# A change to a kernel

A Trainium2 kernel in Tile. Each change is traced through the code before it is run; then its result is given, and at the end why.

## The inputs

From the reference program:

~~~python
D_MODEL = 1024
BATCH = 1
SEQ = 512
DEPTH = 1
DEC_BATCH = 1
DEC_SEQ = 256
PAST_LEN = 128
RWKV_HEADS = 8
RWKV_HEAD_DIM = 64
RWKV_WIDTH = RWKV_HEADS * RWKV_HEAD_DIM
DECAY_LORA = 64
ICLR_LORA = 64
GATE_LORA = 128
RET_HEADS = 4
RET_HEAD_DIM = 128
RET_WIDTH = RET_HEADS * RET_HEAD_DIM
RET_CHUNK = 128
ROPE_BASE = 10000.0
D_FF = 2816
RWKV_COLS = 3 * RWKV_WIDTH + DECAY_LORA + ICLR_LORA + GATE_LORA
RET_COLS = 4 * RET_WIDTH
IN_COLS = RWKV_COLS + RET_COLS + 2 * D_MODEL
ALPHA = (2.0 * DEPTH) ** 0.25
BETA = (8.0 * DEPTH) ** -0.25
LN_EPS = 1e-5
RWKV_GN_EPS = 64e-5
RET_GN_EPS = 1e-6
F32 = jnp.float32
kernel_name = 'hybrid_rwkv7_retention_macaron_encoder'
_first_inputs = setup_inputs
_narrow_inputs = setup_inputs
~~~

The reference program's inputs, by name, type and shape:

~~~text
x_prompt: float32 [1, 512, 1024]
x_sample: float32 [1, 256, 1024]
ffn1_up: float32 [1, 1024, 5632]
ffn1_down: float32 [1, 2816, 1024]
ln1_g: float32 [1, 1024]
ln1_b: float32 [1, 1024]
w_in: float32 [1, 1024, 5888]
shift_prev: float32 [1, 1792]
shift_next: float32 [1, 1792]
rwkv_w0: float32 [1, 2, 512]
rwkv_w2: float32 [1, 2, 64, 512]
rwkv_a0: float32 [1, 2, 512]
rwkv_a2: float32 [1, 2, 64, 512]
rwkv_g2: float32 [1, 128, 512]
rwkv_k_k: float32 [1, 512]
rwkv_k_a: float32 [1, 512]
rwkv_r_k: float32 [1, 8, 64]
rwkv_lnx_g: float32 [1, 512]
rwkv_lnx_b: float32 [1, 512]
w_branch_a: float32 [1, 512, 1024]
w_branch_b: float32 [1, 512, 1024]
w_out: float32 [1, 1024, 1024]
ln2_g: float32 [1, 1024]
ln2_b: float32 [1, 1024]
ffn2_up: float32 [1, 1024, 5632]
ffn2_down: float32 [1, 2816, 1024]
ln3_g: float32 [1, 1024]
ln3_b: float32 [1, 1024]
~~~

## The kernel

This version passes the check below.

~~~python
from contextlib import ExitStack
import numpy as np
import concourse.bass as bass
import concourse.tile as tile
from concourse import mybir
F32 = mybir.dt.float32
F32R = mybir.dt.float32r
BF16 = mybir.dt.bfloat16
AF = mybir.ActivationFunctionType
ALU = mybir.AluOpType
AX = mybir.AxisListType
PSUM = bass.MemoryType.PSUM
DRAM = bass.MemoryType.DRAM
P = 128
D = 1024
KT = D // P
TP, TS = 512, 256
T = TP + TS
SEGS = ((0, TP), (TP, T))
FF = 2816
NF = FF // P
W = 512
NFT = W // P
NH = 64
C = 64
NC = T // C
RH = 4
ALPHA = 2.0 ** 0.25
LN_EPS = 1e-5
KAPPA = float(np.exp(-0.5))
RET_OFF = 384
RET_W = RET_OFF + TP
V_LN = {1: 0, 2: 16, 3: 32}
V_SP, V_SN, V_W0, V_A0 = 48, 62, 76, 84
V_KK, V_KA, V_RK, V_LG, V_LB = 92, 96, 100, 104, 108
NV = 112
class Builder:
    def __init__(self, ctx, tc, I, O, dbg=None):
        self.tc, self.nc, self.I, self.O, self.dbg = tc, tc.nc, I, O, dbg or {}
        self.const = ctx.enter_context(tc.tile_pool(name="const", bufs=1))
        self.wp = ctx.enter_context(tc.tile_pool(name="wp", bufs=2))
        self.xp = ctx.enter_context(tc.tile_pool(name="xp", bufs=8))
        self.dram = ctx.enter_context(tc.tile_pool(name="dr", bufs=1, space=DRAM))
        self.bp = None
        self.n = 0
    def nm(self, s):
        self.n += 1
        return f"{s}{self.n}"
    def psum(self, ctx, **bufs):
        self.pb = bufs
        self.ps = ctx.enter_context(self.tc.tile_pool(name=self.nm("ps"), bufs=1, space=PSUM))
    def pool(self, ctx, name, bufs):
        return ctx.enter_context(self.tc.tile_pool(name=self.nm(name), bufs=bufs))
    def b3(self, s, pool=None):
        return (pool or self.bp).tile([P, T], F32, tag="b3", name=self.nm(s))
    def mmps(self):
        return self.ps.tile([P, T], F32, tag="mm", name=self.nm("mm"), bufs=self.pb["mm"])
    def bank(self, tag="pc"):
        return self.ps.tile([P, 512], F32, tag=tag, name=self.nm(tag), bufs=self.pb[tag])
    def small(self, w, x):
        out = []
        for a, b in SEGS:
            ps = self.bank()[:, :b - a]
            self.nc.tensor.matmul(ps, w, x[:, a:b], start=True, stop=True)
            out.append((a, b, ps))
        return out
    def dump(self, key, ap, dst=None):
        if key in self.dbg:
            self.nc.sync.dma_start(self.dbg[key] if dst is None else dst(self.dbg[key]), ap)
    def load(self, name, shape, pool=None):
        t = (pool or self.const).tile(shape, F32, name=self.nm(name))
        self.nc.sync.dma_start(t, self.I[name])
        return t
    def consts(self):
        nc = self.nc
        self.vec = vec = self.load("vec", [P, NV])
        self.eps = self.const.tile([P, 4], F32, name="eps")
        for i, v in enumerate((4 * LN_EPS, LN_EPS, 64e-5, 1e-6)):
            nc.vector.memset(self.eps[:, i:i + 1], v)
        self.ones = self.const.tile([P, P], F32, name="ones")
        nc.vector.memset(self.ones, 1.0 / D)
        self.onesd = self.const.tile([P, P], F32, name="onesd")
        nc.vector.memset(self.onesd, 1.0 / P)
        self.ident = self.load("ident", [P, P])
        self.bones = self.load("bones", [P, P])
        self.bmean = self.const.tile([P, P], F32, name="bmean")
        nc.scalar.mul(self.bmean, self.bones, 1.0 / NH)
        self.mask = self.load("mask", [P, 1, 2, C])
        self.flip = self.load("flip", [C, C])
        self.vm = self.const.tile([P, 14], F32, name="vm")
        nc.vector.tensor_tensor(out=self.vm, in0=vec[:, V_SP:V_SP + 14], in1=vec[:, V_SN:V_SN + 14], op=ALU.add)
        nc.vector.tensor_scalar(self.vm, self.vm, -1.0, 1.0, ALU.mult, ALU.add)
        self.ka1 = self.const.tile([P, 4], F32, name="ka1")
        nc.vector.tensor_scalar(self.ka1, vec[:, V_KA:V_KA + 4], -1.0, 1.0, ALU.mult, ALU.add)
        self.ka2 = self.const.tile([P, 4], F32, name="ka2")
        nc.vector.tensor_scalar(self.ka2, self.ka1, 2.0, None, ALU.mult)
    def vcol(self, i):
        return self.vec[:, i:i + 1]
    def wtile(self, src, dims):
        nc = self.nc
        n = dims[0] * dims[1]
        raw = self.wp.tile([P, D], F32, tag="wr", name=self.nm("wr"))[:, :n]
        hi = self.wp.tile([P, D], F32R, tag="wh", name=self.nm("wh"))[:, :n]
        lo = self.wp.tile([P, D], F32R, tag="wl", name=self.nm("wl"))[:, :n]
        nc.sync.dma_start(raw.rearrange("p (a b) -> p a b", b=dims[1]), src)
        nc.scalar.copy(hi, raw)
        nc.vector.tensor_tensor(out=lo, in0=raw, in1=hi.bitcast(F32), op=ALU.subtract)
        return tuple(t.rearrange("p (a b) -> p a b", b=dims[1]) for t in (hi, lo))
    def split(self, src, hi, lo):
        self.nc.scalar.copy(hi, src)
        self.nc.vector.tensor_tensor(out=lo, in0=src, in1=hi.bitcast(F32), op=ALU.subtract)
    def mm3(self, ps, wt, xs, segs=SEGS):
        wh, wl = wt
        n = len(xs)
        for k, (xh, xl) in enumerate(xs):
            for i, (w, x) in enumerate(((wh, xh), (wh, xl), (wl, xh))):
                for a, b in segs:
                    o = ps[a, b] if isinstance(ps, dict) else ps[:, a:b]
                    self.nc.tensor.matmul(o, w[:, k], x[:, a:b], start=(k == 0 and i == 0),
                                          stop=(k == n - 1 and i == 2))
    def mmf(self, ps, w, x, segs=SEGS):
        for a, b in segs:
            self.nc.tensor.matmul(ps[:, a:b], w, x[:, a:b], start=True, stop=True)
    def proj(self, i):
        ps = self.mmps()
        self.mm3(ps, self.wtile(self.I["w_in"][i], (KT, P)), self.xs)
        return ps
    def xpair(self):
        h = self.xp.tile([P, T], F32R, tag="xh", name=self.nm("xh"))
        l = self.xp.tile([P, T], F32R, tag="xl", name=self.nm("xl"))
        return h, l
    def rsqrt(self, p, eps, o, t):
        nc = self.nc
        nc.scalar.activation(o, p, AF.Ln, bias=eps)
        nc.scalar.activation(o, o, AF.Exp, scale=-0.5)
        nc.vector.tensor_tensor(out=t, in0=o, in1=o, op=ALU.mult)
        nc.vector.scalar_tensor_tensor(out=t, in0=p, scalar=eps, in1=t, op0=ALU.add, op1=ALU.mult)
        nc.vector.scalar_tensor_tensor(out=o, in0=t, scalar=3.0, in1=o, op0=ALU.subtract, op1=ALU.mult)
    def layer_norm(self, pool, z, idx, eps_i, xs, seg, out=None):
        nc = self.nc
        g0 = V_LN[idx]
        a, b = seg
        n = b - a
        t2 = lambda s: pool.tile([P, TP], F32, tag="ln" + s, name=self.nm("ln"))[:, :n]
        acc, rs, tmp = t2("a"), t2("r"), t2("t")
        nc.vector.tensor_tensor(out=acc, in0=z[0][:, a:b], in1=z[1][:, a:b], op=ALU.add)
        for k in range(2, KT):
            nc.vector.tensor_tensor(out=acc, in0=acc, in1=z[k][:, a:b], op=ALU.add)
        mean = self.bank()[:, :n]
        nc.tensor.matmul(mean, self.ones, acc, start=True, stop=True)
        acc2 = t2("a")
        for k in range(KT):
            nc.vector.tensor_tensor(out=z[k][:, a:b], in0=z[k][:, a:b], in1=mean, op=ALU.subtract)
            dst = t2("s") if k else acc2
            nc.scalar.activation(dst, z[k][:, a:b], AF.Square)
            if k:
                nc.vector.tensor_tensor(out=acc2, in0=acc2, in1=dst, op=ALU.add)
        var = self.bank()[:, :n]
        nc.tensor.matmul(var, self.ones, acc2, start=True, stop=True)
        self.rsqrt(var, self.eps[:, eps_i:eps_i + 1], rs, tmp)
        for k in range(KT):
            zk = z[k][:, a:b]
            nc.vector.scalar_tensor_tensor(out=zk, in0=zk, scalar=-0.5, in1=rs, op0=ALU.mult, op1=ALU.mult)
            nc.scalar.activation(zk, zk, AF.Identity, bias=self.vcol(g0 + 8 + k), scale=self.vcol(g0 + k))
            if xs is not None:
                self.split(zk, xs[k][0][:, a:b], xs[k][1][:, a:b])
            if out is not None:
                nc.sync.dma_start(out[:, k, a:b], zk)
    def ffn(self, z, xs, up, down, after):
        nc = self.nc
        chunks, j = [], 0
        for n in (8, 7, 7):
            chunks.append(list(range(j, j + n)))
            j += n
        with ExitStack() as ctx:
            hp = self.pool(ctx, "hp", 9)
            hs = {}
            def do_up(j):
                pg = self.mmps()
                self.mm3(pg, self.wtile(up[j, :, 0], (KT, P)), xs)
                s = self.b3("s")
                nc.scalar.activation(s, pg, AF.Silu)
                pu = self.mmps()
                self.mm3(pu, self.wtile(up[j, :, 1], (KT, P)), xs)
                nc.vector.tensor_tensor(out=s, in0=s, in1=pu, op=ALU.mult)
                h = hp.tile([P, T], F32R, tag="hh", name=self.nm("hh"))
                l = hp.tile([P, T], F32R, tag="hl", name=self.nm("hl"))
                self.split(s, h, l)
                hs[j] = (h, l)
            def do_down(ci, segs=SEGS):
                ch = chunks[ci]
                a, b = segs[0][0], segs[-1][1]
                for n in range(KT):
                    ps = self.mmps()
                    self.mm3(ps, self.wtile(down[n, :, ch[0]:ch[-1] + 1], (len(ch), P)), [hs[j] for j in ch], segs)
                    if ci == 0:
                        nc.vector.scalar_tensor_tensor(out=z[n], in0=z[n], scalar=2.0 * ALPHA, in1=ps,
                                                       op0=ALU.mult, op1=ALU.add)
                    else:
                        nc.vector.tensor_tensor(out=z[n][:, a:b], in0=z[n][:, a:b], in1=ps[:, a:b], op=ALU.add)
            for ci, ch in enumerate(chunks):
                for q, j in enumerate(ch):
                    do_up(j)
                    if q == 0 and ci:
                        do_down(ci - 1)
            for seg in SEGS:
                do_down(len(chunks) - 1, (seg,))
                after(seg)
    def rope(self, ps, hi, lo):
        nc = self.nc
        sw, t = self.b3("sw", self.rb), self.b3("rt", self.rb)
        nc.scalar.copy(sw[0:NH], ps[NH:P])
        nc.scalar.copy(sw[NH:P], ps[0:NH])
        for a, b in SEGS:
            nc.vector.tensor_tensor(out=t[:, a:b], in0=ps[:, a:b], in1=self.cos[:, :b - a], op=ALU.mult)
            nc.vector.tensor_tensor(out=sw[:, a:b], in0=sw[:, a:b], in1=self.sin[:, :b - a], op=ALU.mult)
        nc.vector.tensor_tensor(out=t, in0=t, in1=sw, op=ALU.add)
        self.split(t, hi, lo)
    def ret_pools(self, ctx):
        rp = self.rp = self.pool(ctx, "rp", 1)
        self.rb = self.pool(ctx, "rb", 3)
        self.cos = self.load("cos", [P, TP], rp)
        self.sin = self.load("sin", [P, TP], rp)
    def ret_values(self, hp):
        nc, I, rp = self.nc, self.I, self.rp
        vh = rp.tile([P, 6, 256], F32R, tag="vh", name=self.nm("vh"))
        vl = rp.tile([P, 6, 256], F32R, tag="vl", name=self.nm("vl"))
        pv = []
        ws = []
        for kh in range(2):
            i = 22 + 2 * hp
            src = I["w_in"][i:i + 2, :, 4 * kh:4 * kh + 4].rearrange("w p k c -> p w k c")
            raw = self.wp.tile([P, 2, 4, P], F32, tag="wr", name=self.nm("wr"))
            wh = self.wp.tile([P, 2, 4, P], F32R, tag="wh", name=self.nm("wh"))
            wl = self.wp.tile([P, 2, 4, P], F32R, tag="wl", name=self.nm("wl"))
            for w in range(2):
                nc.sync.dma_start(raw[:, w], src[:, w])
            self.split(raw, wh, wl)
            ws.append((wh, wl))
        for tt in range(6):
            if tt % 3 == 0:
                pv.append(self.mmps())
            dst = pv[tt // 3][:, (tt % 3) * 256:(tt % 3) * 256 + 256]
            ts = slice(tt * P, tt * P + P)
            for k in range(KT):
                xh, xl = self.xs[k]
                wh, wl = ws[k // 4]
                for q, (x, w) in enumerate(((xh, wh), (xh, wl), (xl, wh))):
                    nc.tensor.matmul(dst, x[:, ts], w[:, :, k % 4], start=(k == 0 and q == 0),
                                     stop=(k == KT - 1 and q == 2))
            if tt % 3 < 2:
                continue
            g = tt // 3
            v = self.b3("v", self.rb)
            nc.scalar.copy(v, pv[g])
            mu = rp.tile([P, 6, 1], F32, tag="mu", name=self.nm("mu"))
            v3 = v.rearrange("p (a e) -> p a e", e=P)
            nc.vector.tensor_reduce(out=mu, in_=v3, op=ALU.add, axis=AX.X)
            nc.vector.tensor_scalar(mu, mu, 1.0 / P, None, ALU.mult)
            nc.vector.tensor_tensor(out=v3, in0=v3, in1=mu.to_broadcast([P, 6, P]), op=ALU.subtract)
            sl = slice(3 * g, 3 * g + 3)
            self.split(v.rearrange("p (a e) -> p a e", e=256), vh[:, sl], vl[:, sl])
        self.rv = (vh, vl)
        yield
    def ret_seq(self, yd):
        nc, I, rp = self.nc, self.I, self.rp
        for h in range(RH):
            if h % 2 == 0:
                yield from self.ret_values(h // 2)
            hc = slice(h % 2 * P, h % 2 * P + P)
            vh, vl = (t[:, :, hc] for t in self.rv)
            qk = []
            for part in range(2):
                hi = rp.tile([P, T], F32R, tag=f"qh{part}", name=self.nm("qh"))
                lo = rp.tile([P, T], F32R, tag=f"ql{part}", name=self.nm("ql"))
                self.rope(self.proj(14 + 4 * part + h), hi, lo)
                qk.append((hi, lo))
                yield
            (qh, ql), (kh, kl) = qk
            G = rp.tile([P, RET_W], F32, tag="G", name=self.nm("G"))
            nc.sync.dma_start(G, I["ret"][h])
            sh = rp.tile([P, 5 * TP], F32R, tag="sh", name=self.nm("sh"))
            sl = rp.tile([P, 5 * TP], F32R, tag="sl", name=self.nm("sl"))
            at = lambda a, j, n: slice(4 * a + j * n, 4 * a + j * n + n)
            segs = lambda j: [(a, b) for a, b in SEGS if a + j * P < b]
            for j in range(TP // P):
                sp_ = self.mmps()
                for a, b in segs(j):
                    js = slice(a + j * P, a + j * P + P)
                    for q, (k, x) in enumerate(((kh, qh), (kh, ql), (kl, qh))):
                        nc.tensor.matmul(sp_[:, a:b], k[:, js], x[:, a:b], start=(q == 0), stop=(q == 2))
                s = self.b3("s", self.rb)
                g0 = RET_OFF - j * P
                for a, b in segs(j):
                    nc.vector.tensor_tensor(out=s[:, a:b], in0=sp_[:, a:b], in1=G[:, g0:g0 + b - a], op=ALU.mult)
                for a, b in segs(j):
                    sj = at(a, j, b - a)
                    self.split(s[:, a:b], sh[:, sj], sl[:, sj])
                yield
            gs = self.b3("gs", self.rb)
            nc.scalar.activation(gs, self.proj(26 + h), AF.Silu)
            op = self.mmps()
            for a, b in SEGS:
                nj = (b - a) // P
                for j in range(nj):
                    for q, (v, x) in enumerate(((vh, sh), (vh, sl), (vl, sh))):
                        nc.tensor.matmul(op[:, a:b], v[:, a // P + j], x[:, at(a, j, b - a)], start=(j == 0 and q == 0),
                                         stop=(j == nj - 1 and q == 2))
            rs, sq = self.b3("ors", self.rb), self.b3("osq", self.rb)
            nc.scalar.activation(sq, op, AF.Square)
            nc.vector.tensor_tensor(out=gs, in0=op, in1=gs, op=ALU.mult)
            for a, b, var in self.small(self.onesd, sq):
                self.rsqrt(var, self.eps[:, 3:4], rs[:, a:b], sq[:, a:b])
            nc.vector.scalar_tensor_tensor(out=rs, in0=gs, scalar=-0.5, in1=rs, op0=ALU.mult, op1=ALU.mult)
            nc.sync.dma_start(yd[h], rs)
            self.dump("yb", rs, lambda d: d[:, h])
            yield
    def shift(self, i, o):
        nc = self.nc
        ps = self.proj(i)
        nc.scalar.activation(o, ps, AF.Copy, scale=self.vm[:, i:i + 1])
        for a, b in SEGS:
            nc.vector.scalar_tensor_tensor(out=o[:, a + 1:b], in0=ps[:, a:b - 1], scalar=self.vcol(V_SP + i),
                                           in1=o[:, a + 1:b], op0=ALU.mult, op1=ALU.add)
            nc.vector.scalar_tensor_tensor(out=o[:, a:b - 1], in0=ps[:, a + 1:b], scalar=self.vcol(V_SN + i),
                                           in1=o[:, a:b - 1], op0=ALU.mult, op1=ALU.add)
        return o
    def prep(self, fill):
        nc = self.nc
        dt = lambda n, w: self.dram.tile([n, P, w], F32, name=self.nm("dd"))
        self.ard, self.kbd, self.vrd, self.ydd = dt(8, 2 * T), dt(8, 2 * T), dt(8, T), dt(8, T)
        self.bvd, self.ggd = dt(4, T), dt(4, T)
        self.pcs = self.const.tile([P, 2 * NFT, NC, 1], F32, name="pcs")
        pp = self.pp
        if True:
            lo = self.load("lora", [P, 2, W], pp)
            g2 = self.load("g2", [P, W], pp)
            self.reset = pp.tile([P, NC, C], BF16, name="reset")
            nc.vector.memset(self.reset, 1.0)
            nc.vector.memset(self.reset[:, :, 0:1], 0.0)
            lt = pp.tile([P, T], F32, name="lt")
            u = self.shift(12, self.t3("t"))
            nc.scalar.activation(lt[0:64], u[0:64], AF.Tanh)
            nc.scalar.copy(lt[64:P], u[64:P])
            sg = self.shift(13, self.t3("r"))
            nc.scalar.activation(sg, sg, AF.Sigmoid)
            for f in range(NFT):
                g = self.t3("e1")
                for a, b, ps in self.small(g2[:, f * P:f * P + P], sg):
                    nc.scalar.copy(g[:, a:b], ps)
                nc.sync.dma_start(self.ggd[f], g)
            for f in range(NFT):
                self.prep_f(f, lt, lo[:, :, f * P:f * P + P], fill)
            while fill():
                pass
    def t3(self, tag):
        bufs = {"k": 2, "r": 2, "e1": 2, "a": 3, "vc": 2}.get(tag, 1)
        return self.pp.tile([P, T], F32, tag=tag, name=self.nm(tag), bufs=bufs)
    def prep_f(self, f, lt, lo, fill):
        nc, pp = self.nc, self.pp
        ch = lambda t: t.rearrange("p (c t) -> p c t", t=C)
        k = self.shift(4 + f, self.t3("k"))
        fill()
        kk, t, m = self.t3("kk"), self.t3("t"), self.t3("m")
        nc.scalar.activation(kk, k, AF.Copy, scale=self.vcol(V_KK + f))
        nc.scalar.activation(t, kk, AF.Square)
        for a, b, ss in self.small(self.bones, t):
            nc.vector.tensor_scalar(m[:, a:b], ss, 1e-24, 65536.0, ALU.max, ALU.mult)
        nc.scalar.activation(t, m, AF.Ln)
        nc.scalar.activation(t, t, AF.Exp, scale=-0.5)
        nc.vector.tensor_tensor(out=m, in0=m, in1=t, op=ALU.mult)
        nc.vector.tensor_tensor(out=m, in0=m, in1=t, op=ALU.mult)
        nc.vector.scalar_tensor_tensor(out=t, in0=m, scalar=3.0, in1=t, op0=ALU.subtract, op1=ALU.mult)
        nc.vector.scalar_tensor_tensor(out=kk, in0=kk, scalar=-128.0, in1=t, op0=ALU.mult, op1=ALU.mult)
        r = self.shift(f, self.t3("r"))
        fill()
        aa = []
        for d in range(2):
            u = 2 * f + d
            rev = (lambda t: t[:, ::-1]) if d else (lambda t: t)
            e2, e1 = self.t3("e2"), self.t3("e1")
            for p, q, zw in self.small(lo[0:64, d], lt[0:64]):
                nc.scalar.activation(e1[:, p:q], zw, AF.Sigmoid, bias=self.vcol(V_W0 + 4 * d + f))
            a = self.t3("a")
            for p, q, za in self.small(lo[64:P, d], lt[64:P]):
                nc.scalar.activation(a[:, p:q], za, AF.Sigmoid, bias=self.vcol(V_A0 + 4 * d + f))
            nc.vector.tensor_tensor_scan(e2, self.reset.rearrange("p c t -> p (c t)"), rev(e1), 0.0, ALU.mult, ALU.add)
            nc.scalar.activation(e1, e2, AF.Exp, scale=-KAPPA)
            nc.scalar.activation(e2, e2, AF.Exp, scale=KAPPA)
            aa.append(a)
            fill()
            ar = pp.tile([P, NC, 2, C], F32, tag="ar", name=self.nm("ar"))
            kb = pp.tile([P, NC, 2, C], F32, tag="kb", name=self.nm("kb"))
            e1c, e2c, kkc = ch(e1), ch(e2), ch(rev(kk))
            nc.scalar.copy(self.pcs[:, u], e1c[:, :, C - 1:C])
            nc.scalar.copy(ar[:, :, 1, 0:1], kkc[:, :, 0:1])
            nc.vector.tensor_tensor(out=ar[:, :, 1, 1:C], in0=kkc[:, :, 1:C], in1=e1c[:, :, 0:C - 1], op=ALU.mult)
            nc.vector.tensor_tensor(out=ar[:, :, 0], in0=ch(rev(r)), in1=e1c, op=ALU.mult)
            kt, bt, ac = kb[:, :, 0], kb[:, :, 1], ch(rev(a))
            nc.scalar.activation(kt, ac, AF.Identity, bias=self.ka1[:, f:f + 1], scale=self.vcol(V_KA + f))
            nc.vector.tensor_tensor(out=kt, in0=kt, in1=ch(rev(k)), op=ALU.mult)
            nc.vector.tensor_tensor(out=kt, in0=kt, in1=e2c, op=ALU.mult)
            nc.vector.tensor_tensor(out=bt, in0=ac, in1=kkc, op=ALU.mult)
            nc.vector.scalar_tensor_tensor(out=bt, in0=bt, scalar=-1.0, in1=e2c, op0=ALU.mult, op1=ALU.mult)
            nc.sync.dma_start(self.ard[u], ar.rearrange("p c a t -> p (c a t)"))
            nc.sync.dma_start(self.kbd[u], kb.rearrange("p c a t -> p (c a t)"))
            fill()
        v = self.shift(8 + f, self.t3("v"))
        fill()
        vc = self.t3("vc")
        for a, b, vmean in self.small(self.bmean, v):
            nc.vector.tensor_tensor(out=vc[:, a:b], in0=v[:, a:b], in1=vmean, op=ALU.subtract)
        nc.sync.dma_start(self.vrd[2 * f], vc)
        fill()
        vr = self.t3("vc")
        nc.scalar.copy(vr, vc[:, ::-1])
        nc.sync.dma_start(self.vrd[2 * f + 1], vr)
        q = aa[0]
        nc.vector.tensor_tensor(out=q, in0=q, in1=aa[1], op=ALU.add)
        nc.scalar.activation(q, q, AF.Identity, bias=self.ka2[:, f:f + 1], scale=self.vcol(V_KA + f))
        nc.vector.tensor_tensor(out=q, in0=q, in1=k, op=ALU.mult)
        nc.vector.scalar_tensor_tensor(out=q, in0=q, scalar=self.vcol(V_RK + f), in1=r, op0=ALU.mult, op1=ALU.mult)
        for a, b, bon in self.small(self.bones, q):
            nc.vector.tensor_tensor(out=v[:, a:b], in0=v[:, a:b], in1=bon, op=ALU.mult)
        nc.sync.dma_start(self.bvd[f], v)
    def gate(self, i, gd):
        t = self.sp.tile([P, T], F32, tag="gt", name=self.nm("gt"))
        wt = self.wtile(self.I["w_in"][30 + i], (KT, P))
        ps = {(a, b): self.bank("m1")[:, :b - a] for a, b in SEGS}
        self.mm3(ps, wt, self.xs)
        for (a, b), p in ps.items():
            self.nc.scalar.activation(t[:, a:b], p, AF.Sigmoid)
        self.nc.sync.dma_start(gd[i], t)
    def scan(self, gd):
        nc = self.nc
        with ExitStack() as ctx:
            self.sp = sp = self.pool(ctx, "sp", 2)
            self.sbd = {}
            for d in range(2):
                for q in range(2):
                    t = sp.tile([P, P], F32, name=self.nm("sbd"), bufs=1)
                    nc.gpsimd.memset(t, 0.0)
                    self.sbd[d, q] = t
            for u in range(2 * NFT):
                self.unit(u)
            for i in range(2 * KT):
                self.gate(i, gd)
    def unit(self, u):
        nc, sp = self.nc, self.sp
        d = u % 2
        flat = lambda t: t.rearrange("p a t -> p (a t)")
        ar = sp.tile([P, NC, 2, C], F32, tag="ar", name=self.nm("ar"), bufs=3)
        kb = sp.tile([P, NC, 2, C], F32, tag="kb", name=self.nm("kb"), bufs=1)
        vr = sp.tile([P, T], F32, tag="vr", name=self.nm("vr"), bufs=1)
        nc.sync.dma_start(kb.rearrange("p c a t -> p (c a t)"), self.kbd[u])
        nc.sync.dma_start(ar.rearrange("p c a t -> p (c a t)"), self.ard[u])
        nc.sync.dma_start(vr, self.vrd[u])
        sc = sp.tile([P, NC, 2, 3, C], F32, tag="sc", name=self.nm("sc"), bufs=3)
        vu = sp.tile([P, NC, 2, C], F32, tag="vu", name=self.nm("vu"), bufs=3)
        for g in range(3):
            cs = slice(4 * g, 4 * g + 4)
            pb = [self.bank().rearrange("p (c a s) -> p c a s", a=2, s=C) for _ in range(2)]
            for i in range(4):
                c = 4 * g + i
                for h in range(2):
                    hs = slice(64 * h, 64 * h + 64)
                    nc.tensor.matmul(flat(pb[h][:, i]), flat(kb[hs, c]), flat(ar[hs, c]), start=True, stop=True)
            for h in range(2):
                nc.vector.tensor_tensor(out=sc[:, cs, h, 0:3:2], in0=pb[h], in1=self.mask.to_broadcast([P, 4, 2, C]),
                                        op=ALU.mult)
        x = self.invert_load(sc)
        for g in range(3):
            cs = slice(4 * g, 4 * g + 4)
            pt = self.bank().rearrange("p (c h s) -> p c h s", h=2, s=C)
            for i in range(4):
                nc.tensor.transpose(flat(pt[:, i]), flat(kb[:, 4 * g + i]), self.ident)
            nc.scalar.copy(sc[:, cs, :, 1], pt)
            pt = self.bank().rearrange("p (c s) -> p c s", s=P)
            for i in range(2):
                c0 = (4 * g + 2 * i) * C
                nc.tensor.transpose(pt[:, i], vr[:, c0:c0 + P], self.ident)
            for e in range(2):
                nc.scalar.copy(vu[0:64, 4 * g + e:4 * g + 4:2].rearrange("p c h t -> p c (h t)"),
                               pt[64 * e:64 * e + 64, 0:2])
            pw = self.bank().rearrange("p (c h s) -> p c h s", h=2, s=C)
            for i in range(4):
                c = 4 * g + i
                for h in range(2):
                    nc.tensor.matmul(pw[64:P, i, h], sc[0:64, c, h, 2], vu[0:64, c, h], start=True, stop=True)
            nc.scalar.copy(vu[64:P, cs], pw[64:P])
        self.invert(d, sc, x)
        for i in range(8):
            for q in range(2):
                c0, n = ((4, 8), (0, 4))[q] if d else ((0, 8), (8, 4))[q]
                if i < n:
                    self.step(d, q, i, c0 + i, i == n - 1, ar, sc, vu, self.pcs[:, u])
        yt = sp.tile([P, T], F32, tag="yt", name=self.nm("yt"), bufs=1)
        for a, b in SEGS:
            py = self.bank(f"st{d}")[:, :b - a]
            for c in range(a // C, b // C):
                cd = NC - 1 - c if d else c
                nc.tensor.transpose(py[:, c * C - a:c * C + C - a], flat(ar[0:64, cd]),
                                    self.flip if d else self.ident[0:64, 0:64])
            nc.scalar.copy(yt[:, a:b], py)
        nc.sync.dma_start(self.ydd[u], yt)
    def invert_load(self, sc):
        nc, sp = self.nc, self.sp
        d1 = self.dram.tile([2, 24, 32, 32], F32, name=self.nm("d1"))
        x = sp.tile([48, 32, 32], F32, tag="x", name=self.nm("x"))
        blk = [sc[64 + 32 * i:96 + 32 * i, :, :, 2, 32 * i:32 * i + 32].rearrange("p c h t -> p (c h) t")
               for i in range(2)]
        for i in range(2):
            nc.gpsimd.dma_start(d1[i].rearrange("b r c -> r b c"), blk[i])
        nc.gpsimd.dma_start(x, d1.rearrange("i b r c -> (i b) r c"))
        return x, blk
    def invert(self, d, sc, xb):
        nc, sp = self.nc, self.sp
        x, blk = xb
        d2 = self.dram.tile([2, 24, 32, 32], F32, name=self.nm("d2"))
        tm = sp.tile([48, 240], F32, tag="xt", name=self.nm("xt"), bufs=1)
        for t in range(30, 0, -1):
            n = 31 - t
            tv = tm[:, :t * n].rearrange("p (a b) -> p a b", b=n)
            nc.gpsimd.tensor_tensor(out=tv, in0=x[:, 0:t, t:t + 1].to_broadcast([48, t, n]),
                                    in1=x[:, t:t + 1, t + 1:].to_broadcast([48, t, n]), op=ALU.mult)
            nc.gpsimd.tensor_tensor(out=x[:, 0:t, t + 1:], in0=x[:, 0:t, t + 1:], in1=tv, op=ALU.add)
        nc.gpsimd.memset(x.rearrange("p a b -> p (a b)")[:, ::33], 1.0)
        nc.gpsimd.dma_start(d2.rearrange("i b r c -> (i b) r c"), x)
        for i in range(2):
            nc.gpsimd.dma_start(blk[i], d2[i].rearrange("b r c -> r b c"))
        xt = sp.tile([P, 24, 32], F32, tag="xtr", name=self.nm("xtr"), bufs=1)
        sc2 = sc.rearrange("p c h a t -> p (c h) a t")[:, :, 2]
        nc.vector.transpose(out=xt[64:96], in_=sc2[64:96, :, 0:32])
        for lo, hi in ((0, 16), (16, 24)):
            pq = self.bank(f"st{d}").rearrange("p (b s) -> p b s", s=32)
            for b in range(lo, hi):
                nc.tensor.matmul(pq[96:P, b - lo], sc2[64:96, b, 32:64], xt[64:96, b], start=True, stop=True)
            nc.vector.tensor_copy(xt[96:P, lo:hi], pq[96:P, :hi - lo])
            pq = self.bank(f"st{d}").rearrange("p (b s) -> p b s", s=32)
            for b in range(lo, hi):
                nc.tensor.matmul(pq[64:96, b - lo], xt[96:P, b], sc2[96:P, b, 32:64], start=True, stop=True)
            nc.vector.tensor_copy(sc2[64:96, lo:hi, 32:64], pq[64:96, :hi - lo])
    def step(self, d, s, i, c, last, ar, sc, vu, pc):
        nc, sp = self.nc, self.sp
        flat = lambda t: t.rearrange("p a t -> p (a t)")
        y = flat(ar[0:64, c])
        S = self.sbd[d, s]
        st = self.bank(f"st{d}")
        pw, pu, ps = st[:, 0:128], st[64:P, 128:256], st[:, 256:384]
        w = vu[64:P, c]
        if i:
            nc.tensor.matmul(pw, flat(ar[:, c]), S, start=True, stop=True)
            wt = sp.tile([P, 2, C], F32, tag=f"wt{d}{s}", name=self.nm("wt"), bufs=1)
            nc.vector.tensor_tensor(out=flat(wt[64:P]), in0=pw[64:P], in1=flat(w), op=ALU.add)
            nc.scalar.copy(y, pw[0:64])
            w = wt[64:P]
            sd = sp.tile([P, P], F32, tag=f"sd{d}{s}", name=self.nm("sd"), bufs=1)
            nc.scalar.activation(sd, S, AF.Copy, scale=pc[:, c])
        for h in range(2):
            nc.tensor.matmul(pu[:, 64 * h:64 * h + 64], sc[64:P, c, h, 2], w[:, h], start=True, stop=True)
        nc.vector.tensor_copy(flat(vu[64:P, c]), pu)
        for h in range(2):
            nc.tensor.matmul(ps[:, 64 * h:64 * h + 64], flat(sc[:, c, h, 0:2]), vu[:, c, h], start=True, stop=True)
        if not last:
            for h in range(2):
                hs = slice(64 * h, 64 * h + 64)
                if i:
                    nc.vector.scalar_tensor_tensor(out=S[hs, hs], in0=ps[64:P, hs], scalar=pc[hs, c],
                                                   in1=sd[hs, hs], op0=ALU.mult, op1=ALU.add)
                else:
                    nc.vector.tensor_scalar(S[hs, hs], ps[64:P, hs], pc[hs, c], None, ALU.mult)
        if i:
            nc.vector.tensor_tensor(out=y, in0=ps[0:64], in1=y, op=ALU.add)
        else:
            nc.scalar.copy(y, ps[0:64])
    def branch(self, raws, pool):
        out = []
        for raw in raws:
            h = pool.tile([P, T], F32R, tag="yh", name=self.nm("yh"))
            l = pool.tile([P, T], F32R, tag="yl", name=self.nm("yl"))
            self.split(raw, h, l)
            out.append((h, l))
        return out
    def load_b3(self, src):
        t = self.b3("ld")
        self.nc.sync.dma_start(t, src)
        return t
    def finish(self, f):
        nc = self.nc
        y, y1 = self.load_b3(self.ydd[2 * f]), self.load_b3(self.ydd[2 * f + 1])
        bv, g = self.load_b3(self.bvd[f]), self.load_b3(self.ggd[f])
        nc.vector.tensor_tensor(out=y, in0=y, in1=y1, op=ALU.add)
        sq, rs = y1, self.b3("yrs")
        nc.scalar.activation(sq, y, AF.Square)
        for a, b, var in self.small(self.bmean, sq):
            self.rsqrt(var, self.eps[:, 2:3], rs[:, a:b], sq[:, a:b])
        nc.vector.scalar_tensor_tensor(out=y, in0=y, scalar=-0.5, in1=rs, op0=ALU.mult, op1=ALU.mult)
        nc.scalar.activation(y, y, AF.Identity, bias=self.vcol(V_LB + f), scale=self.vcol(V_LG + f))
        nc.vector.tensor_tensor(out=y, in0=y, in1=bv, op=ALU.add)
        nc.vector.tensor_tensor(out=y, in0=y, in1=g, op=ALU.mult)
        self.dump("ya", y, lambda dd: dd[:, f])
        return y
    def merge(self, zp, yb, gd):
        nc, I = self.nc, self.I
        with ExitStack() as ctx0:
            mp = self.pool(ctx0, "mp", 8)
            ms = []
            with ExitStack() as ctx:
                self.bp = self.pool(ctx, "b3", 11)
                yp = self.pool(ctx, "yp", 4)
                m = [self.b3("m", zp) for _ in range(KT)]
                for part, (w, g0) in enumerate((("w_b", KT), ("w_a", 0))):
                    if part:
                        ys = self.branch((self.finish(f) for f in range(NFT)), yp)
                    else:
                        ys = self.branch((self.load_b3(yb[h]) for h in range(RH)), yp)
                    for n in range(KT):
                        s = self.load_b3(gd[g0 + n])
                        ps = self.mmps()
                        self.mm3(ps, self.wtile(I[w][n], (4, P)), ys)
                        if part:
                            nc.vector.tensor_tensor(out=s, in0=s, in1=ps, op=ALU.mult)
                            nc.vector.tensor_tensor(out=m[n], in0=m[n], in1=s, op=ALU.add)
                            h = mp.tile([P, T], F32R, tag="mh", name=self.nm("mh"))
                            l = mp.tile([P, T], F32R, tag="ml", name=self.nm("ml"))
                            self.split(m[n], h, l)
                            ms.append((h, l))
                            self.dump("mix", m[n], lambda d: d[:, n])
                        else:
                            nc.vector.tensor_tensor(out=m[n], in0=s, in1=ps, op=ALU.mult)
            lp = self.pool(ctx0, "lp", 2)
            z = [self.b3("z", zp) for _ in range(KT)]
            for n in range(KT):
                h, l = self.xs[n]
                nc.scalar.mul(z[n], h.bitcast(F32), ALPHA)
                nc.vector.scalar_tensor_tensor(out=z[n], in0=l.bitcast(F32), scalar=ALPHA, in1=z[n], op0=ALU.mult, op1=ALU.add)
            self.xs = [self.xpair() for _ in range(KT)]
            for seg in SEGS:
                a, b = seg
                for n in range(KT):
                    ps = self.mmps()
                    self.mm3(ps, self.wtile(I["w_out"][n], (KT, P)), ms, (seg,))
                    nc.vector.tensor_tensor(out=z[n][:, a:b], in0=z[n][:, a:b], in1=ps[:, a:b], op=ALU.add)
                self.layer_norm(lp, z, 2, 1, self.xs, seg)
        return z
    def build(self, stages=9):
        nc, I, O = self.nc, self.I, self.O
        yb = self.dram.tile([4, P, T], F32, name="ybd")
        gd = self.dram.tile([2 * KT, P, T], F32, name="gd")
        with ExitStack() as ctx:
            self.psum(ctx, mm=3, pc=2)
            self.first(ctx)
        with ExitStack() as ctx:
            self.psum(ctx, mm=3, pc=2)
            self.pp = self.pool(ctx, "pp", 1)
            self.ret_pools(ctx)
            seq = self.ret_seq(yb)
            self.prep(lambda: next(seq, 0) is None)
        with ExitStack() as ctx:
            self.psum(ctx, m1=2, pc=2, st0=2, st1=2)
            self.scan(gd)
        with ExitStack() as ctx:
            self.psum(ctx, mm=3, pc=2)
            zp = self.pool(ctx, "zp", 8)
            z = self.merge(zp, yb, gd)
            for k in range(KT):
                self.dump("x2", z[k], lambda d: d[:, k])
            self.bp = self.pool(ctx, "b3", 3)
            lp = self.pool(ctx, "lp", 2)
            self.ffn(z, self.xs, I["f2u"], I["f2d"], lambda seg: self.layer_norm(lp, z, 3, 0, None, seg, O["y"]))
    def first(self, ctx):
        nc, I = self.nc, self.I
        zp = self.pool(ctx, "zp", 8)
        self.bp = self.pool(ctx, "b3", 3)
        lp = self.pool(ctx, "lp", 2)
        z = [self.b3("z", zp) for _ in range(KT)]
        xs = [self.xpair() for _ in range(KT)]
        for a, b in SEGS:
            for k in range(KT):
                nc.sync.dma_start(z[k][:, a:b], I["xT"][:, k, a:b])
                self.split(z[k][:, a:b], xs[k][0][:, a:b], xs[k][1][:, a:b])
        self.consts()
        def after(seg):
            if seg[0] == 0:
                self.xs = [self.xpair() for _ in range(KT)]
            self.layer_norm(lp, z, 1, 0, self.xs, seg)
        self.ffn(z, xs, I["f1u"], I["f1d"], after)
        for k in range(KT):
            self.dump("x1", z[k], lambda d: d[:, k])
def tokens_t(a, b):
    x = np.concatenate([a.reshape(TP, D), b.reshape(TS, D)], 0)
    return np.ascontiguousarray(x.T.reshape(KT, P, T).transpose(1, 0, 2))
def host_arrays(inputs):
    g = {k: np.asarray(v) for k, v in inputs.items()}
    A = {}
    A["xT"] = tokens_t(g["x_prompt"], g["x_sample"])
    for n, (u, d) in (("1", ("ffn1_up", "ffn1_down")), ("2", ("ffn2_up", "ffn2_down"))):
        A[f"f{n}u"] = g[u][0].reshape(KT, P, 2, NF, P).transpose(3, 1, 2, 0, 4)
        A[f"f{n}d"] = g[d][0].reshape(NF, P, KT, P).transpose(2, 1, 0, 3)
    w_in = g["w_in"][0]
    cols = np.arange(w_in.shape[1])
    q0 = 3 * W + 256
    for part in range(2):
        for h in range(RH):
            s = q0 + part * W + h * P
            cols[s:s + P] = s + np.concatenate([np.arange(0, P, 2), np.arange(1, P, 2)])
    A["w_in"] = w_in[:, cols].reshape(KT, P, 46, P).transpose(2, 1, 0, 3)
    A["w_a"] = g["w_branch_a"][0].reshape(4, P, KT, P).transpose(2, 1, 0, 3)
    A["w_b"] = g["w_branch_b"][0].reshape(4, P, KT, P).transpose(2, 1, 0, 3)
    A["w_out"] = g["w_out"][0].reshape(KT, P, KT, P).transpose(2, 1, 0, 3)
    rows = [g[k][0].reshape(-1, P) for k in (
        "ln1_g", "ln1_b", "ln2_g", "ln2_b", "ln3_g", "ln3_b", "shift_prev", "shift_next", "rwkv_w0", "rwkv_a0",
        "rwkv_k_k", "rwkv_k_a", "rwkv_r_k", "rwkv_lnx_g", "rwkv_lnx_b")]
    A["vec"] = np.concatenate(rows, 0).T
    A["lora"] = np.concatenate([g["rwkv_w2"][0].transpose(1, 0, 2), g["rwkv_a2"][0].transpose(1, 0, 2)], 0)
    A["g2"] = g["rwkv_g2"][0]
    f32 = np.float32
    A["ident"] = np.eye(P, dtype=f32)
    A["bones"] = np.kron(np.eye(2), np.ones((NH, NH))).astype(f32)
    s = np.arange(C)
    strict = (s[:, None] < s[None, :]).astype(f32)
    incl = (s[:, None] <= s[None, :]).astype(f32)
    A["mask"] = np.tile(np.concatenate([incl, strict], 1), (2, 1)).reshape(P, 1, 2, C)
    A["flip"] = np.ascontiguousarray(np.eye(C, dtype=f32)[::-1])
    angle = np.float32(1.0) / np.power(np.float32(10000.0), np.linspace(0.0, 1.0, NH, dtype=f32))
    theta = (np.arange(TP, dtype=f32)[None, :] * np.concatenate([angle, angle])[:, None]).astype(f32)
    A["cos"] = np.cos(theta).astype(f32)
    A["sin"] = (np.sin(theta) * np.where(np.arange(P) < NH, -1.0, 1.0)[:, None]).astype(f32)
    m = np.arange(RET_W)[None, :] - RET_OFF - np.arange(P)[:, None]
    gam = 1.0 - 2.0 ** (-5.0 - np.arange(RH))
    A["ret"] = np.stack([(gm ** np.abs(m)) * (P ** -0.5) for gm in gam]).astype(f32)
    return {k: np.ascontiguousarray(v) for k, v in A.items()}
_OUTS = {"y": (P, KT, T)}
def kernel(**inputs):
    import concourse.bacc as _bacc
    import concourse.tile as _tile
    from concourse.bass_utils import run_bass_kernel_spmd as _run
    arrays = host_arrays(inputs)
    nc = _bacc.Bacc("TRN2", target_bir_lowering=False, num_devices=1)
    I = {k: nc.dram_tensor(f"in_{k}", v.shape, mybir.dt.from_np(v.dtype), kind="ExternalInput").ap()
         for k, v in arrays.items()}
    O = {k: nc.dram_tensor(f"out_{k}", s, F32, kind="ExternalOutput").ap() for k, s in _OUTS.items()}
    with _tile.TileContext(nc) as tc, ExitStack() as ctx:
        Builder(ctx, tc, I, O).build()
    r = _run(nc, [{f"in_{k}": v for k, v in arrays.items()}], core_ids=[0])
    y = r.results[0]["out_y"].transpose(1, 0, 2).reshape(D, T).T
    return (np.ascontiguousarray(y[:TP]).reshape(1, TP, D), np.ascontiguousarray(y[TP:]).reshape(1, TS, D))
~~~

## The check

Each version is built for the chip and then run in the instruction-level simulator with its race detector on. The run must end, and the outputs must be finite and agree with the reference within bounds. A version can fail by a data race, a semaphore race, a deadlock, NaN or inf, wrong values, a read of memory that it has not written, or a refusal by the build. The simulator fills memory that was never written with NaN and refuses most reads of bytes that still belong to an earlier tile. Tile gives a tile its slot at its first write; tiles of one tag take their slots in the order in which the code first writes them, while other ready work may be reordered; a deadlock over slots is found when the kernel is built. The race detector takes semaphore waits and drains, with what follows from them, as order. Queue order serves between TensorE's matmuls and transposes, except in the row-tile case below; on another engine it does not order a compute instruction's write after an earlier compute instruction's read, whatever the distance. It also counts as data races, when nothing orders them, two engines on one PSUM bank and 32-partition quadrant, reads included; two matmuls from different row tiles of one tiling mode into one bank and quadrant; and two Pool instructions in which different Q7 cores both read or both write the same 16 partitions, the cores being counted from each operand's start partition. A wait on an engine's compute instruction covers its earlier compute instructions. Most reads of SBUF or PSUM bytes last written under another tensor's name are refused, padding included.

## Change 1, to the kernel above

~~~diff
--- before.py
+++ after.py
@@ -441,14 +441,43 @@
                     t = sp.tile([P, P], F32, name=self.nm("sbd"), bufs=1)
                     nc.gpsimd.memset(t, 0.0)
                     self.sbd[d, q] = t
-            for u in range(2 * NFT):
-                self.unit(u)
+            for f in range(NFT):
+                self.pair(f)
             for i in range(2 * KT):
                 self.gate(i, gd)
-    def unit(self, u):
+    def pair(self, f):
+        sp = self.sp
+        us = [self.load_unit(2 * f)]
+        self.scores(*us[0])
+        self.outer(*us[0])
+        us.append(self.load_unit(2 * f + 1))
+        self.scores(*us[1])
+        x = self.invert_load([t[3] for t in us])
+        self.outer(*us[1])
+        self.invert(x)
+        for d in range(2):
+            self.join(d, us[d][3])
+        for i in range(8):
+            for d in range(2):
+                ar, _, _, sc, vu = us[d]
+                for q in range(2):
+                    c0, n = ((4, 8), (0, 4))[q] if d else ((0, 8), (8, 4))[q]
+                    if i < n:
+                        self.step(d, q, i, c0 + i, i == n - 1, ar, sc, vu, self.pcs[:, 2 * f + d])
+        for d in range(2):
+            ar = us[d][0]
+            yt = sp.tile([P, T], F32, tag="yt", name=self.nm("yt"), bufs=1)
+            for a, b in SEGS:
+                py = self.bank(f"st{d}")[:, :b - a]
+                for c in range(a // C, b // C):
+                    cd = NC - 1 - c if d else c
+                    self.nc.tensor.transpose(py[:, c * C - a:c * C + C - a],
+                                             ar[0:64, cd].rearrange("p a t -> p (a t)"),
+                                             self.flip if d else self.ident[0:64, 0:64])
+                self.nc.scalar.copy(yt[:, a:b], py)
+            self.nc.sync.dma_start(self.ydd[2 * f + d], yt)
+    def load_unit(self, u):
         nc, sp = self.nc, self.sp
-        d = u % 2
-        flat = lambda t: t.rearrange("p a t -> p (a t)")
         ar = sp.tile([P, NC, 2, C], F32, tag="ar", name=self.nm("ar"), bufs=3)
         kb = sp.tile([P, NC, 2, C], F32, tag="kb", name=self.nm("kb"), bufs=1)
         vr = sp.tile([P, T], F32, tag="vr", name=self.nm("vr"), bufs=1)
@@ -457,6 +486,10 @@
         nc.sync.dma_start(vr, self.vrd[u])
         sc = sp.tile([P, NC, 2, 3, C], F32, tag="sc", name=self.nm("sc"), bufs=3)
         vu = sp.tile([P, NC, 2, C], F32, tag="vu", name=self.nm("vu"), bufs=3)
+        return ar, kb, vr, sc, vu
+    def scores(self, ar, kb, vr, sc, vu):
+        nc = self.nc
+        flat = lambda t: t.rearrange("p a t -> p (a t)")
         for g in range(3):
             cs = slice(4 * g, 4 * g + 4)
             pb = [self.bank().rearrange("p (c a s) -> p c a s", a=2, s=C) for _ in range(2)]
@@ -468,7 +501,9 @@
             for h in range(2):
                 nc.vector.tensor_tensor(out=sc[:, cs, h, 0:3:2], in0=pb[h], in1=self.mask.to_broadcast([P, 4, 2, C]),
                                         op=ALU.mult)
-        x = self.invert_load(sc)
+    def outer(self, ar, kb, vr, sc, vu):
+        nc = self.nc
+        flat = lambda t: t.rearrange("p a t -> p (a t)")
         for g in range(3):
             cs = slice(4 * g, 4 * g + 4)
             pt = self.bank().rearrange("p (c h s) -> p c h s", h=2, s=C)
@@ -488,46 +523,35 @@
                 for h in range(2):
                     nc.tensor.matmul(pw[64:P, i, h], sc[0:64, c, h, 2], vu[0:64, c, h], start=True, stop=True)
             nc.scalar.copy(vu[64:P, cs], pw[64:P])
-        self.invert(d, sc, x)
-        for i in range(8):
-            for q in range(2):
-                c0, n = ((4, 8), (0, 4))[q] if d else ((0, 8), (8, 4))[q]
-                if i < n:
-                    self.step(d, q, i, c0 + i, i == n - 1, ar, sc, vu, self.pcs[:, u])
-        yt = sp.tile([P, T], F32, tag="yt", name=self.nm("yt"), bufs=1)
-        for a, b in SEGS:
-            py = self.bank(f"st{d}")[:, :b - a]
-            for c in range(a // C, b // C):
-                cd = NC - 1 - c if d else c
-                nc.tensor.transpose(py[:, c * C - a:c * C + C - a], flat(ar[0:64, cd]),
-                                    self.flip if d else self.ident[0:64, 0:64])
-            nc.scalar.copy(yt[:, a:b], py)
-        nc.sync.dma_start(self.ydd[u], yt)
-    def invert_load(self, sc):
+    def invert_load(self, scs):
         nc, sp = self.nc, self.sp
-        d1 = self.dram.tile([2, 24, 32, 32], F32, name=self.nm("d1"))
-        x = sp.tile([48, 32, 32], F32, tag="x", name=self.nm("x"))
-        blk = [sc[64 + 32 * i:96 + 32 * i, :, :, 2, 32 * i:32 * i + 32].rearrange("p c h t -> p (c h) t")
-               for i in range(2)]
-        for i in range(2):
-            nc.gpsimd.dma_start(d1[i].rearrange("b r c -> r b c"), blk[i])
-        nc.gpsimd.dma_start(x, d1.rearrange("i b r c -> (i b) r c"))
+        d1 = self.dram.tile([2, 2, 24, 32, 32], F32, name=self.nm("d1"))
+        x = sp.tile([96, 32, 32], F32, tag="x", name=self.nm("x"), bufs=1)
+        blk = [[sc[64 + 32 * i:96 + 32 * i, :, :, 2, 32 * i:32 * i + 32].rearrange("p c h t -> p (c h) t")
+                for i in range(2)] for sc in scs]
+        for u in range(2):
+            for i in range(2):
+                nc.sync.dma_start(d1[u, i].rearrange("b r c -> r b c"), blk[u][i])
+        nc.sync.dma_start(x, d1.rearrange("u i b r c -> (u i b) r c"))
         return x, blk
-    def invert(self, d, sc, xb):
+    def invert(self, xb):
         nc, sp = self.nc, self.sp
         x, blk = xb
-        d2 = self.dram.tile([2, 24, 32, 32], F32, name=self.nm("d2"))
-        tm = sp.tile([48, 240], F32, tag="xt", name=self.nm("xt"), bufs=1)
+        d2 = self.dram.tile([2, 2, 24, 32, 32], F32, name=self.nm("d2"))
+        tm = sp.tile([96, 240], F32, tag="xt", name=self.nm("xt"), bufs=1)
         for t in range(30, 0, -1):
             n = 31 - t
             tv = tm[:, :t * n].rearrange("p (a b) -> p a b", b=n)
-            nc.gpsimd.tensor_tensor(out=tv, in0=x[:, 0:t, t:t + 1].to_broadcast([48, t, n]),
-                                    in1=x[:, t:t + 1, t + 1:].to_broadcast([48, t, n]), op=ALU.mult)
-            nc.gpsimd.tensor_tensor(out=x[:, 0:t, t + 1:], in0=x[:, 0:t, t + 1:], in1=tv, op=ALU.add)
-        nc.gpsimd.memset(x.rearrange("p a b -> p (a b)")[:, ::33], 1.0)
-        nc.gpsimd.dma_start(d2.rearrange("i b r c -> (i b) r c"), x)
-        for i in range(2):
-            nc.gpsimd.dma_start(blk[i], d2[i].rearrange("b r c -> r b c"))
+            nc.vector.tensor_tensor(out=tv, in0=x[:, 0:t, t:t + 1].to_broadcast([96, t, n]),
+                                    in1=x[:, t:t + 1, t + 1:].to_broadcast([96, t, n]), op=ALU.mult)
+            nc.vector.tensor_tensor(out=x[:, 0:t, t + 1:], in0=x[:, 0:t, t + 1:], in1=tv, op=ALU.add)
+        nc.vector.memset(x.rearrange("p a b -> p (a b)")[:, ::33], 1.0)
+        nc.sync.dma_start(d2.rearrange("u i b r c -> (u i b) r c"), x)
+        for u in range(2):
+            for i in range(2):
+                nc.sync.dma_start(blk[u][i], d2[u, i].rearrange("b r c -> r b c"))
+    def join(self, d, sc):
+        nc, sp = self.nc, self.sp
         xt = sp.tile([P, 24, 32], F32, tag="xtr", name=self.nm("xtr"), bufs=1)
         sc2 = sc.rearrange("p c h a t -> p (c h) a t")[:, :, 2]
         nc.vector.transpose(out=xt[64:96], in_=sc2[64:96, :, 0:32])
~~~

### Trace

**Step 1: the hunks.**
- `scan`: eight calls of `unit(u)` become four calls of `pair(f)`. The `sbd` tiles and the gates stay.
- `pair`: sets the order load, scores, outer for u=2f, then load, scores for 2f+1, `invert_load` on both `sc` tiles, outer, `invert`, two `join` calls, steps interleaved over d, and two output passes. It touches tags `ar`, `kb`, `vr`, `sc`, `vu`, `yt`, `st0`, `st1`.
- `load_unit`, `scores`, `outer`: the old body of `unit`, cut in three, with tags `ar`, `sc`, `vu` at bufs=3 and `kb`, `vr` at bufs=1.
- `invert_load`: `d1` becomes [2,2,24,32,32], `x` becomes [96,32,32] with bufs=1, and DMAs move from gpsimd to sync.
- `invert`: `d2` has the same new shape, `tm` is [96,240], and the arithmetic moves from gpsimd to vector.
- `join`: the old tail of `invert`, using tag `xtr` and banks `st{d}`.

**Step 2: names and arguments.** `load_unit` returns `ar, kb, vr, sc, vu`, so `t[3]` is `sc`, and `scores(*us[0])` and `outer(*us[0])` match their signatures. `scores` uses `nc`, `flat`, `self.bank`, `self.mask`; `outer` uses `flat`, `self.ident`. Both define `nc` and `flat`. `join(self, d, sc)` defines `nc, sp`, and its tail needs only `d`, `sc`, `xt`, `sc2`. The d that `load_unit` lost is not used there. All names resolve.

**Step 3: does single-buffered `kb` or `vr` clash with two live units?** For f=0, `kb` of u=0 is written by DMA, read in `scores(*us[0])`, and last read by the transposes of `outer(*us[0])`. Only then does the code call `load_unit(1)`. `vr` is last read in the same outer. The second unit's `kb` is read in `scores(*us[1])` and `outer(*us[1])`, before pair 1 loads. One slot is enough because `outer(*us[0])` stands before the second load.

**Step 4: `ar`, `sc`, `vu` slots.** Each has three slots. Pair 0 takes slots 0 and 1, and pair 1's first unit takes slot 2. Pair 1's second unit needs one of the two slots of pair 0, whose tenants are last read in pair 0's steps (`sc`, `vu`) or output transposes (`ar`). Those precede in code order and need nothing of pair 1. Middle trip, f=2: the first unit takes slot 1, held by u=1, finished in pair 0. Last trip, f=3, follows in the same way. In program order at most two are live, and every tag is first written in code order, so no cycle over slots can be formed here.

**Step 5: `x`, `xt`, `xtr`, `yt`, all one slot.** `x` is loaded once per pair and last read by the store to `d2`; the next pair writes it later. `xtr` belongs to `join(0)`, whose last read is its second matmul group, before `join(1)` makes its transpose. `yt` for d=0 ends at its DMA before d=1 writes. Program order satisfies all four. Space: `x` keeps 32·32·4 = 4096 bytes per partition and loses one buffer, `tm` keeps 960 bytes, and nothing grows.

**Step 6: index mapping through DRAM.** `blk[u][i]` is partitions 64+32i to 95+32i, 24 (c h) blocks, 32 columns, shape [32,24,32]. `d1[u, i]` rearranged `b r c -> r b c` is [32,24,32]. The load `(u i b) r c` gives 2·2·24 = 96 partitions, so u=1, i=0, b=5 lands on partition 53. `d2` uses the same grouping, and write-back through `d2[u, i]` returns to the same block. Blocks cannot swap between directions.

**Step 7: are DMAs legal on the sync queue?** There is no cast, no accumulation and no transpose flag, so hardware descriptor generation serves. SBUF patterns carry partitions in dim 0 only; later dims step 192 elements and 1. Runs are 128 bytes, 32·24 = 768 per copy, far below 65,535 per engine. One queue does not order a DMA's read after an earlier DMA's write, so `x` must wait for four stores to `d1`; `d1` is a Tile DRAM tile whose accesses are tracked as read after write, and Tile makes the semaphores. Same for `d2` to `blk`.

**Step 8: recurrence on VectorE.** First trip t=30, n=1: `tv` is [96,30,1], in0 is column 30 rows 0–29, in1 is row 30 column 31. The add writes rows 0–29, column 31. Middle t=15, n=16: 240 elements, exactly `tm`. Also t=16, n=15 gives 240. Last t=1, n=30: 30 elements. `x` is wholly loaded and `tv` is written before its read, so no unwritten byte is touched. Both inputs are SBUF fp32 starting at partition 0, the same quadrant, so the hang case of VectorE does not arise.

**Step 9: can the next product overwrite `tm` while the previous add reads it?** The product at t−1 reads `x` row t−1, columns t to 31, and the add at t wrote row t−1, columns t+1 to 31. That is a true read after write. The Trainium skill's page "VectorE: DVE Perf Modes" warns that the pipeline drain does not secure it, so a semaphore wait is needed; Tile tracks the dependency and emits it, and that wait covers the add's reads of `tm` too. The in-place add has equal in0 and out patterns. The memset at `::33` touches 0, 33, …, 1023, thirty-two diagonal elements that no product reads. Its value 1.0 is finite fp32, and the store to `d2` follows it as a tracked reader.

**Step 10: does a moved read see changed `sc`?** `outer(*us[1])` still follows `invert_load`, which only reads `sc`. Outer writes plane 1 and reads `sc[0:64, c, h, 2]`. The write-back goes to partitions 64–127 of plane 2, disjoint from that read. `join(0)` reads plane 2 at 64–127 after the write-back of both blocks, tracked in `sc`. Steps then read the joined plane. The values are those the old order gave.

**Step 11: PSUM.** The pool is m1=2, pc=2, st0=2, st1=2, eight banks. The pc sequence is scores, outer, scores, outer, with each bank evacuated before reuse. In `join`, the products with K rows 64–96 and 96–128 go to separate `st{d}` tiles, and a slot passes on only after the vector copy. Steps at i=0: d=0 q=0 c=0, q=1 c=8; d=1 q=0 c=4, q=1 c=0. At i=3, d=1 q=1 is last; at i=7, only d=0 q=0 and d=1 q=0 run... 

**Step 12: correction and state.** For d=1, `((4, 8), (0, 4))` gives q=0 eight chunks 4–11 and q=1 four, so step 11's list stands. At i=7 the two q=0 steps are last. `sbd[d, q]` is keyed by direction, so interleaving d does not mix states, and i=0 rewrites both diagonal blocks for each pair. `wt{d}{s}` and `sd{d}{s}` are likewise keyed. `pcs[:, 2 * f + d]` matches the old `u`, as does `ydd[2 * f + d]`.

**Step 13: weighing.** The riskiest new access is the vector recurrence on the single `x` and `tm`, closed by the overlap of `x[:, t:t + 1, t + 1:]` with the preceding add's output. The next is the shared DRAM bounce, closed by the matching `(u i b)` grouping. No fault was found in slots, banks, indices or operands. The forecast is a pass, with small residual doubt over scheduler behaviour that the printed lines do not show.

Verdict before the run: it passes the check (chance of passing: 90 in 100).

### Result

The version passed the check.

## Why change 1 passed

A near version deadlocked:

~~~text
DeadlockException: Deadlock detected!
Tile kb847_7081 (needed by I-7083, InstDMACopy from kernel.py::485) is waiting for a slot of tag 'kb' of pool 'sp836' (bufs=1); all of that tag's slots are held by kb842_7073.
Tile vr848_7082 (needed by I-7085, InstDMACopy from kernel.py::487) is waiting for a slot of tag 'vr' of pool 'sp836' (bufs=1); all of that tag's slots are held by vr843_7074.
Tile ar970_7849 (needed by I-7853, InstDMACopy from kernel.py::486) is waiting for a slot of tag 'ar' of pool 'sp836' (bufs=3); all of that tag's slots are held by ar841_7072, ar846_7080, ar965_7841.
[cut]
~~~

From that version to this one:

~~~diff
--- before.py
+++ after.py
@@ -448,12 +448,11 @@
     def pair(self, f):
         sp = self.sp
-        us = []
-        for d in range(2):
-            us.append(self.load_unit(2 * f + d))
-        for d in range(2):
-            self.scores(*us[d])
+        us = [self.load_unit(2 * f)]
+        self.scores(*us[0])
+        self.outer(*us[0])
+        us.append(self.load_unit(2 * f + 1))
+        self.scores(*us[1])
         x = self.invert_load([t[3] for t in us])
-        for d in range(2):
-            self.outer(*us[d])
+        self.outer(*us[1])
         self.invert(x)
         for d in range(2):
~~~

The easiest place to break was tag `kb` (and `vr`), with `bufs=1`, now that two units overlap in `pair`. The line `self.outer(*us[0])` before `us.append(self.load_unit(2 * f + 1))` keeps it right. The last reads of the first `kb` and `vr` are the transposes in `outer`, so their slots can be released before the second unit's DMAs write.

The near version loaded both units, then scored both, and only then ran `outer`. Its message says `kb847_7081` waits on the slot held by `kb842_7073`, and `vr848_7082` on `vr843_7074`. The release of `kb842` needs the first unit's `outer` transposes. Those write `pc` bank tiles that come after the second unit's score tiles in code order, and the second unit's scores need `kb847`. By the check's rule that tiles of one tag are first written in code order, that closes the cycle. The part through `pc` is read from the code, because the printed part of the message names no `pc` tile. The later wait of `ar970_7849`, with three holders of `ar`, is likely a consequence, since a stuck pair never finishes with its `ar`.

The rest holds as well. `sc`, `vu` and `ar` have three slots for two live units, and `(u i b)` is used on both DRAM bounces.

The trace in hindsight. Step 3 decided it: `kb` and `vr` get by with one slot "because `outer(*us[0])` stands before the second load", which is exactly where the near version differs. It did not show how the reverse order would lock through the `pc` tiles, and step 13 ranked the vector recurrence above this slot order as the riskiest access. Steps 7 and 9 rested on Tile drawing the waits for the DRAM bounce and for `x` and `tm`; the clean run with the race detector settles those for the simulator. The doubt about scheduler behaviour in step 13 is settled for this build. Behaviour on the chip is not run.

To carry over. When a change makes two units overlap, check for each tag with `bufs=1` that the first unit's last reader stands in the code before the second unit's first write, and follow the shared PSUM tag's order for a cycle back to that reader.
